# A change to a kernel

A Trainium2 kernel in raw Bass. Each change is traced through the code before it is run; then its result is given, and at the end why.

## The inputs

From the reference program:

~~~python
D_MODEL = 2048
BATCH = 1
SEQ = 256
DEPTH = 2
N_MEM = 256
EPS = 1e-6
N_EVEN = (DEPTH + 1) // 2
N_ODD = DEPTH // 2
SB_HEADS = 4
SB_HEAD_DIM = 256
SB_WIDTH = SB_HEADS * SB_HEAD_DIM
SB_BLOCK = 128
SB_MASK_VALUE = -1e4
POOL_WINDOWS = (2, 4, 8, 16)
POOL_GROUPS = len(POOL_WINDOWS)
POOL_WIDTH = D_MODEL - SB_WIDTH
POOL_GROUP_DIM = POOL_WIDTH // POOL_GROUPS
EVEN_IN = 3 * SB_WIDTH + POOL_WIDTH
GLA_HEADS = 4
GLA_KEY_DIM = D_MODEL // 2
GLA_VAL_DIM = D_MODEL
GLA_HK = GLA_KEY_DIM // GLA_HEADS
GLA_HV = GLA_VAL_DIM // GLA_HEADS
GLA_GATE_RANK = 16
GLA_GATE_NORMALIZER = 16.0
GLA_CHUNK = 64
ODD_IN = 2 * GLA_KEY_DIM + 2 * GLA_VAL_DIM + GLA_GATE_RANK
X_HEADS = 4
X_HEAD_DIM = D_MODEL // X_HEADS
D_FF = -(-8 * D_MODEL // (3 * 256)) * 256
kernel_name = "stickbreak_pool_gla_hybrid_trunk"
F32 = jnp.float32
_drawn_inputs = setup_inputs
def setup_inputs(seed: int = 0) -> dict:
    key = jax.random.key(seed)
    ks = jax.random.split(key, 20)
    def nrm(k, shape, fan_in):
        return jax.random.normal(k, shape, F32) * (fan_in ** -0.5)
    D = D_MODEL
    return {
        "x": jax.random.normal(ks[0], (BATCH, SEQ, D), F32),
        "mem": jax.random.normal(ks[1], (BATCH, N_MEM, D), F32),
        "norms": 1.0 + 0.1 * jax.random.normal(ks[2], (DEPTH, 6, D), F32),
        "mem_norm": 1.0 + 0.1 * jax.random.normal(ks[3], (D,), F32),
        "even_w_in": nrm(ks[4], (N_EVEN, D, EVEN_IN), D),
        "pool_w": nrm(ks[5], (N_EVEN, POOL_GROUPS, POOL_GROUP_DIM, POOL_GROUP_DIM), POOL_GROUP_DIM),
        "pool_scale": 1.0 + 0.1 * jax.random.normal(ks[6], (N_EVEN, POOL_WIDTH), F32),
        "even_w_out": nrm(ks[7], (N_EVEN, D, D), D),
        "odd_w_in": nrm(ks[8], (N_ODD, D, ODD_IN), D),
        "gla_gate_w": nrm(ks[9], (N_ODD, GLA_GATE_RANK, GLA_KEY_DIM), GLA_GATE_RANK),
        "gla_gate_b": 0.1 * jax.random.normal(ks[10], (N_ODD, GLA_KEY_DIM), F32),
        "gla_gnorm": 1.0 + 0.1 * jax.random.normal(ks[11], (N_ODD, GLA_HV), F32),
        "odd_w_out": nrm(ks[12], (N_ODD, GLA_VAL_DIM, D), GLA_VAL_DIM),
        "xattn_wq": nrm(ks[13], (DEPTH, D, D), D),
        "xattn_wk": nrm(ks[14], (DEPTH, D, D), D),
        "xattn_wv": nrm(ks[15], (DEPTH, D, D), D),
        "xattn_wo": nrm(ks[16], (DEPTH, D, D), D),
        "ffn_w_gate": nrm(ks[17], (DEPTH, D, D_FF), D),
        "ffn_w_up": nrm(ks[18], (DEPTH, D, D_FF), D),
        "ffn_w_down": nrm(ks[19], (DEPTH, D_FF, D), D_FF),
    }
def setup_inputs(seed=0):
    import zlib
    import numpy as np
    out = dict(_drawn_inputs(seed))
    spreads = {}
    factors = {}
    for name, (base, spread) in spreads.items():
        noise = np.random.default_rng([zlib.crc32(name.encode()), seed]).standard_normal(out[name].shape)
        drawn = base * np.exp(spread * noise) if base else spread * noise
        out[name] = __import__('jax').numpy.asarray(drawn.astype(out[name].dtype))
    for name, factor in factors.items():
        out[name] = (out[name] * factor).astype(out[name].dtype)
    return out
~~~

## The kernel

This version passes the check below. Parts that the changes do not touch are left out, as marked.

~~~python
from collections import namedtuple
from contextlib import ExitStack
import concourse.bass as bass
from concourse import mybir
F32 = mybir.dt.float32
F32R = mybir.dt.float32r
ALU = mybir.AluOpType
ACT = mybir.ActivationFunctionType
AX_X = mybir.AxisListType.X
P = 128
NB = 512
EPS = 1e-6
MASKED = -1e4
CHUNK = 2048
W_SLOTS = 4
HALF = CHUNK // 2
WIDE = 5
# ... lines 18 to 21 left out
def build(nc, x, mem, norms, mem_norm, even_w_in, pool_w, pool_scale, even_w_out, odd_w_in, gate_w,
          gate_b, gnorm, odd_w_out, wq, wk, wv, wo, w_gate, w_up, w_down, out):
    T, D = x.shape
    MT = T // P
    KT = D // P
    FF = w_gate.shape[2]
    FT = FF // P
    LAYERS = norms.shape[0]
    SBH, SBD = 4, 256
    SBW = SBH * SBD
    GH, GK, GV, CH = 4, 256, 512, 64
# ... lines 33 to 42 left out
        for summed in seven:
# ... lines 44 to 69 left out
    for l in range(LAYERS):
# ... lines 71 to 90 left out
        stage(f"pre_x{l}", rounds=2)
# ... lines 92 to 95 left out
        stage(f"x_out{l}", (False, True))
        stage(f"pre_ff{l}", rounds=2)
        stage(f"gu{l}", (False,) + (True,) * (STRIPS - 1), rounds=STRIPS, taken=False)
        stage(f"down{l}", rows=FT)
    TURNS = ["pre_x0", "pre_ff0", "pre_mix1", "pre_x1", "pre_ff1"]
    NORMS = [f"{n}{l}" for l in range(LAYERS) for n in ("pre_mix", "pre_x", "pre_ff")]
    POSTS = [f"{n}{l}" for l in range(LAYERS) for n in ("mix_out", "x_out", "down")]
# ... lines 103 to 109 stand in the diff
        return 16 * (RELOADS.index(name) + 1)
    def turn_counts(name, i):
        pl, k = (plan["gla_qk_end"], 0) if name == "gla_qk" and i else (plan[name], i)
        return pl["r"] + k, pl["rf"] + k
    def roots_until(pre):
        return 2 if pre == "mem_norm" else 4 + 4 * (TURNS.index(pre) + 1)
    def strip_of(name, i=0):
        return plan[name]["strips"][i]
    def sums_used(name, i):
        return strip_of(name, i).c + 6 + W_SLOTS
    def cut(w, s):
        return w.rearrange("(s k p) n -> s p k n", s=4, p=P)[s]
    with ExitStack() as ctx:
# ... lines 123 to 132 left out
        def sem(name):
            return ctx.enter_context(nc.semaphore(name))
        KB = 1024
# ... lines 136 to 140 left out
        xres = sb("xres", [MT, D])
# ... lines 142 to 147 left out
        pre_gain = place("pre_gain", [D], F32, stage_at)
        gain = place("gain", [D], F32, area + 48 * KB)
# ... lines 150 to 164 left out
        xg = place("xg", [MT, D], F32, area + 16 * KB)
        hx = place("hx", [MT, D], F32, area + 32 * KB)
# ... lines 167 to 205 left out
        rstd = sb("rstd", [MT])
# ... lines 207 to 211 left out
        half = sb("half", [8])
# ... lines 213 to 222 left out
        ps = ctx.enter_context(nc.psum_tensor("ps", [P, 8, NB], F32))
        kv_dram = nc.dram_tensor("kv_scratch", (LAYERS, 2, P, KT * T), F32, kind="Internal").ap()
        x_dram = nc.dram_tensor("x_scratch", (P, MT * D), F32, kind="Internal").ap()
# ... lines 226 to 228 left out
        snaps_added = sem("snaps_added")
        prod_done = sem("prod_done")
        mid_taken = sem("mid_taken")
        sums_done = sem("sums_done")
# ... lines 233 to 239 stand in the diff
        m0_done = sem("m0_done")
        bank_free = [sem(f"bank_free{i}") for i in range(8)]
        work_full = [None] * WORK + [sem(f"work_full{i}") for i in range(WORK, 8)]
        x_in = sem("x_in")
        x_again = sem("x_again")
# ... lines 245 to 260 left out
        down_done = sem("down_done")
        xs_ready = sem("xs_ready")
        x_final = sem("x_final")
        y_scaled = sem("y_scaled")
# ... lines 265 to 270 stand in the diff
        jit_done = sem("jit_done")
        z_done = sem("z_done")
        z_masked = sem("z_masked")
        l_done = sem("l_done")
# ... lines 275 to 301 left out
        def stepper(eng, s):
            n = [0]
            def then(ins):
                n[0] += 1
                ins.then_inc(s, 1)
                eng.wait_ge(s, n[0])
# ... lines 308 to 314 left out
        def last_quad(st):
            if st.g is None:
                return [[(2, 3, (m0_done, st.a + 2))], [(3, 3, (w_used, st.c + 8 + W_SLOTS))]]
            return [[(0, 2, (m0_done, st.a + 1)), (2, 3, (m0_done, st.a + 2))],
                    [(1, 2, (w_used, st.c + 9 + W_SLOTS)), (3, 3, (w_used, st.c + SUMMED + W_SLOTS))]]
        def last_rows(l):
            down, n0 = plan[f"down{l}"], 5 * l
            first = [(WORK + n, n, (down_done, n0 + n + 1)) for n in range(4)]
            if l < LAYERS - 1:
                done = (w_used, down["c"] + FT + W_SLOTS)
# ... lines 325 to 330 left out
        def _(sp):
            def load(n, src):
# ... lines 333 to 340 left out
                if n >= WIDE:
                    summed, count = slot_free[n - WIDE]
                    sp.wait_ge(add_done if summed else lo_done, count)
# ... lines 344 to 346 left out
                sp.dma_start(dst, src).then_inc(wide_full[n % WIDE], 16)
# ... lines 348 to 358 left out
            def memory(b):
                cols = slice(b * NB, (b + 1) * NB)
                sp.dma_start(memx[:, 0, cols], mem[0:P, cols]).then_inc(mem_in[b], 16)
# ... lines 362 to 372 left out
                    strips("gla_qk", odd_w_in)
                    strips("gla_v", odd_w_in, 2 * GH * GK)
                    strips("gla_r", odd_w_in, 2 * GH * GK + GH * GV)
                    strips("mix_out1", odd_w_out)
# ... lines 377 to 382 left out
            for i, (m, cols) in enumerate(out_parts):
                sp.wait_ge(x_final, i + 1)
                sp.dma_start(out[m * P:(m + 1) * P, cols], xres[:, m, cols]).then_inc(y_out, 16)
            sp.wait_ge(y_out, 16 * len(out_parts))
        @block.gpsimd
        def _(pool):
            then = stepper(pool, pool_step)
            def load_gain(row):
                pool.dma_start(gain[:], row.partition_broadcast(P)).then_inc(gain_in, 16)
            def load_pre_gain(row):
                pool.dma_start(pre_gain[:], row.partition_broadcast(P)).then_inc(pre_gain_in, 16)
# ... lines 394 to 396 left out
            nc.gpsimd.memset(half[:], -0.5).then_inc(consts_done, 1)
# ... lines 398 to 404 left out
            def roots(ms, dst=rstd):
                for m in ms:
                    n_roots[0] += 1
                    pool.wait_ge(var_done, n_roots[0])
                    nc.gpsimd.tensor_tensor(dst[:, m:m + 1], var[:, m:m + 1], half[:, 0:1], ALU.pow)\
# ... lines 410 to 413 left out
            def spill_x(xs):
                for m in range(MT):
                    pool.wait_ge(x_done, xs - 1 + m)
                    pool.dma_start(x_dram[:, m * D:(m + 1) * D], xres[:, m, :]).then_inc(x_kept, 16)
# ... lines 418 to 424 stand in the diff
            pool.wait_ge(h_done, 2)
            pool.wait_ge(work_full[7], plan[f"mk{LAYERS - 1}"]["rf"] + 2)
            for s_kv in kv_out:
# ... lines 428 to 453 left out
            for l in range(LAYERS):
                if l == 0:
                    load_pre_gain(norms[0, 2])
                    pool.wait_ge(w_used, sums_used("sb_vu", 1))
                    pool.dma_start(xres[:], x.rearrange("(m p) n -> p m n", p=P)).then_inc(x_again, 16)
                    pool.wait_ge(bank_free[7], plan["pool_map"]["r"] + 2)
                    load_gain(norms[0, 1])
                else:
# ... lines 462 to 468 left out
                            .then_inc(sc_done, 1)
                    pool.wait_ge(osq_done, 1)
                    nc.gpsimd.tensor_tensor(orstd[:], ovar[:], half[:], ALU.pow).then_inc(oroot_done, 1)
# ... lines 472 to 485 stand in the diff
                pool.dma_start(vx[:].rearrange("p m n -> p (m n)"), kv_dram[l, 1]).then_inc(kv_in, 16)
                pool.wait_ge(pv_done, 8 * (l + 1))
                load_pre_gain(norms[l, 4])
                load_gain(norms[l, 3])
                reload_x(f"x_out{l}", sums_used(f"x_out{l}", 1))
# ... lines 491 to 493 left out
                reload_x(f"gu{l}", sums_used(f"gu{l}", STRIPS - 1))
                if l < LAYERS - 1:
                    pool.wait_ge(work_full[7], plan[f"gu{l}"]["rf"] + STRIPS)
# ... lines 497 to 509 left out
        def _(act):
            then = stepper(act, act_step)
# ... lines 512 to 516 left out
            def hi(c, src):
                act.wait_ge(w_used, c + 1)
                nc.scalar.activation(w_hi[:, c % W_SLOTS, :], src, ACT.Copy).then_inc(hi_done, 2)
            def split(st, s):
                hi(st.c + s, landed(st.n + s))
            def split_halves(st, s):
                c = st.c + s
                act.wait_ge(w_used, c + 1)
                src = landed(st.n + s)
                for h in range(2):
                    part = slice(h * HALF, (h + 1) * HALF)
                    nc.scalar.activation(w_hi[:, c % W_SLOTS, part], src[:, part], ACT.Copy).then_inc(hi_done, 1)
            nothing = lambda: None
# ... lines 530 to 547 left out
            def rest8(st, before_6=nothing, before_7=nothing):
                split(st, 4)
                split(st, 5)
                before_6()
                split(st, 6)
                before_7()
                split(st, 7)
# ... lines 555 to 596 left out
            def token_hi(name):
                s_sum, s_hi, _ = sums_of(name)
                act.wait_ge(sums_done, SUM_STAGES.index(name) + 1)
# ... lines 600 to 633 left out
            def transposed(name, dst, nxt, before_5=nothing, second=nothing, scale=None, pre=None, at_lead=nothing,
                           before_8=nothing, before_9=nothing, at_end=nothing, behind_left=nothing):
                pl = plan[name]
                def first_use():
                    if scale is not None:
                        act.wait_ge(rstd_done, roots_until(pre))
# ... lines 640 to 688 left out
            def turn(st, last, nxt, summed=False):
                early = len(last[1]) > 1
                square_parts(0, last[0])
                if summed:
                    split_halves(st, 0)
                    square_parts(1, last[1][:1])
                else:
                    square_parts(1, last[1][:early])
                    split_halves(st, 0)
                split_halves(st, 1)
                round_transposes(nxt, 0)
                split_halves(st, 2)
                square_parts(1, last[1][early:])
                split_halves(st, 3)
                round_transposes(nxt, 1)
                def new_x():
                    for m in range(MT):
                        xs_squared[0] += 1
                        act.wait_ge(x_done, xs_squared[0])
                        square_x(m)
                return new_x
            def output(name, st_next, nxt):
                st, st1 = plan[name]["strips"]
                rest8(st)
                left_squares = lambda: (square_banks([(0, 0)], 0), square_banks([(1, 0)], 1))
                def take_right():
                    for m in range(MT):
                        if m == 0:
                            act.wait_ge(m0_done, st.a + 2)
                        else:
                            act.wait_ge(w_used, st.c + 8 + W_SLOTS)
                        cols, bank = slice(NB, 2 * NB), ps[:, 2 + m, :]
                        nc.scalar.activation(y[:, m, cols], bank, ACT.Copy)
                        nc.scalar.activation(hx[:, m, cols], bank, ACT.Square, accum_out=ssq_part[:, m, 1:2])                            .then_inc(bank_free[2 + m], 1)
                if st1.g is None:
                    lead(st1, left_squares, lambda: (square_banks([(2, 1)], 0), square_banks([(3, 1)], 1)))
                    rest8(st1, before_7=lambda: (square_banks([(0, 2)], 0), square_banks([(1, 2)], 1)))
                else:
                    lead(st1, left_squares, take_right, lambda: token_hi(name))
                    rest11(st1, y[:, 0, 3 * NB:], y[:, 1, 3 * NB:])
                return turn(st_next, last_quad(st1), nxt, st1.g is not None)
# ... lines 730 to 751 left out
            first = strip_of("mk0")
# ... lines 753 to 789 left out
            for l in range(LAYERS):
# ... lines 791 to 822 left out
                else:
# ... lines 824 to 902 left out
                    nxt = strip_of("mix_out1")
# ... lines 904 to 914 left out
                late = output(f"mix_out{l}", strip_of(f"xq{l}"), f"pre_x{l}")
# ... lines 916 to 939 left out
                late = output(f"x_out{l}", strip_of(f"gu{l}"), f"pre_ff{l}")
                pl = plan[f"gu{l}"]
                gu = pl["strips"]
# ... lines 943 to 970 left out
                jit0 = l * FT
# ... lines 972 to 985 left out
                more = l < LAYERS - 1
                last = last_rows(l)
                if more:
                    late = turn(strip_of("gla_qk"), last, f"pre_mix{l + 1}")
# ... lines 990 to 993 left out
        def _(dve):
            then = stepper(dve, dve_step)
            def src_of(n):
                return wide[n % WIDE][:]
            def split(st, s, halves=None):
                c, at_slot = st.c + s, (st.c + s) % W_SLOTS
                src = src_of(st.n + s)
# ... lines 1001 to 1013 left out
            def add(out, a, b):
# ... lines 1015 to 1017 left out
            nothing = lambda: None
# ... lines 1019 to 1045 left out
            def rest8(st, before_5=nothing, before_7=nothing, before_6=nothing):
                split(st, 4)
                before_5()
                split(st, 5)
                before_6()
                split(st, 6)
                before_7()
                split(st, 7)
# ... lines 1054 to 1067 left out
            def snaps_to_banks(st, q_sb, p5_sb):
                dve.wait_ge(snap, 5 * st.g + 5)
                nc.vector.tensor_tensor(ps[:, 3, :], ps[:, 3, :], p5_sb, ALU.add).then_inc(snaps_added, 1)
                dve.wait_ge(w_used, st.c + 6 + W_SLOTS)
                nc.vector.tensor_tensor(ps[:, 2, :], ps[:, 2, :], q_sb, ALU.add).then_inc(snaps_added, 1)
# ... lines 1073 to 1084 left out
            def token_adds(name):
                s_sum = sums_of(name)[0]
                def first():
                    if name == "sb_qk":
                        dve.wait_ge(w_used, sums_used("mv1", 1))
# ... lines 1090 to 1096 left out
                def second():
# ... lines 1098 to 1103 left out
            def token_lo(name):
                s_sum, s_hi, s_lo = sums_of(name)
                dve.wait_ge(sums_hi, SUM_STAGES.index(name) + 1)
# ... lines 1107 to 1116 left out
            def gain_ready(kind=0):
                gains[kind] += 1
                dve.wait_ge((gain_in, pre_gain_in)[kind], 16 * gains[kind])
            def normed(m, src, g):
                nc.vector.scalar_tensor_tensor(out=y[:, m, :], in0=src[:, m, :], scalar=rstd[:, m:m + 1],
                                               in1=g[:], op0=ALU.mult, op1=ALU.mult).then_inc(h_done, 1)
# ... lines 1123 to 1135 left out
            def take_m1(st, q, dst, scale=None):
                def run():
                    dve.wait_ge(w_used, st.c + 4 * q + 4 + W_SLOTS)
                    src = ps[:, 2 * q + 1, :]
# ... lines 1140 to 1143 left out
            def transposed(name, dst, nxt, before_6=nothing, second=nothing, scale=None, at_lead=nothing,
                           before_7=nothing, before_9=nothing):
                pl, before_5 = plan[name], before_6
                for i, st in enumerate(pl["strips"]):
# ... lines 1148 to 1156 left out
                    if st.g is None:
                        first_sums, other_sums = token_adds(name)
# ... lines 1159 to 1166 left out
                    before_5 = take_last if i else lambda: (take_last(), second())
                return before_5
            def natural(st, dst, col, nxt, before_5=nothing, before_7=nothing, before_1=nothing, at_end=nothing,
                        scale=None, before_3=nothing):
                right = slice(col + NB, col + 2 * NB)
                if st.g is None:
                    rest8(st, before_5, take_m1(st, 0, dst[:, 1, col:col + NB], scale))
                    lead(nxt, before_1, take_m1(st, 1, dst[:, 1, right], scale))
                    at_end()
                    return
                rest11(st, before_5, before_7)
                lead(nxt, before_1, lambda: (before_3(), right_banks(st, (dst[:, 0, right], dst[:, 1, right]), scale)))
# ... lines 1179 to 1197 stand in the diff
                n_parts[0] += 1
                dve.wait_ge(part_done, n_parts[0])
# ... lines 1200 to 1206 stand in the diff
                                                ALU.mult, ALU.add).then_inc(var_done, 1)
                        n_roots[0] += 1
                    else:
                        then(nc.vector.tensor_reduce(ssq[:, m:m + 1], ssq_part[:, m, :], AX_X, ALU.add))
# ... lines 1211 to 1221 stand in the diff
                early = len(last[1]) > 1
                for k, (b, n, _) in enumerate(last[0]):
                    if summed and k == 0:
                        first_bank(0)
# ... lines 1226 to 1238 stand in the diff
                if summed:
                    first_bank(1)
                if known:
                    split(st, 1, (0, 1))
                rest_transposes(nxt, 0)
                if not known:
                    split(st, 1, (0, 1))
                    split(st, 2, (0, 1))
# ... lines 1247 to 1274 stand in the diff
                    def run():
                        for m in range(MT):
                            if m == 0:
# ... lines 1278 to 1322 stand in the diff
                    if scale is None:
                        dve.wait_ge(hi_ev, e0 + k + 1)
                        sl = slice(first_tile + 2 * k, first_tile + 2 * k + 2)
                        nc.vector.tensor_tensor(act_lo[:, sl, :], ps[:, b, :].rearrange("p (k t) -> p k t", t=T),
# ... lines 1327 to 1337 left out
            first = strip_of("mk0")
# ... lines 1339 to 1341 left out
            dve.sem_inc(bank_free[4], 1)
# ... lines 1343 to 1383 left out
            for l in range(LAYERS):
                if l == 0:
# ... lines 1386 to 1394 left out
                    def soft_plus():
                        dve.wait_ge(l_done, 1)
                        nc.vector.scalar_tensor_tensor(out=sp_t[:], in0=zs[:], scalar=0.0, in1=sp_t[:],
                                                       op0=ALU.max, op1=ALU.add).then_inc(sp_done, 1)
                    natural(vu_strips[0], vu, 0, vu_strips[1], take_k, band_less_one, soft_plus)
                    def log_weights():
                        for h in range(SBH):
# ... lines 1402 to 1405 left out
                            dve.sem_inc(bank_free[WORK + h], 1)
# ... lines 1407 to 1415 left out
                else:
                    def gate_rank():
# ... lines 1418 to 1429 left out
                        nc.vector.tensor_scalar(vec[:, 16:24], vec[:, 8:16], -1.0, None, ALU.mult).then_inc(gw_done, 1)
                    def rank_scaled():
# ... lines 1432 to 1435 left out
                        dve.sem_inc(bank_free[4], 1)
# ... lines 1437 to 1471 left out
                    def state_keys():
                        dve.wait_ge(e_done, 3)
                        nc.vector.tensor_tensor(kt_, kt_, flat(gla_e), ALU.mult).then_inc(e_used, 1)
# ... lines 1475 to 1510 left out
                    def normed_heads():
                        dve.wait_ge(oroot_done, 1)
                        dve.wait_ge(gnorm_in, 16)
                        for h in range(GH):
                            for m in range(MT):
                                cols = slice(h * GV, (h + 1) * GV)
# ... lines 1517 to 1525 left out
                    def last_gate(m):
                        times_gate(m, 1, slice(3 * NB, 4 * NB)).then_inc(o_done, 1)
                    dve.wait_ge(r_done, MT)
                    nxt = strip_of("mix_out1")
# ... lines 1530 to 1534 left out
                    split(nxt, 0)
                    first_gates(1)
                    split(nxt, 1)
                    rest_transposes("gla_t", 0)
                    split(nxt, 2)
                    last_gate(1)
# ... lines 1541 to 1548 stand in the diff
                    nc.vector.tensor_scalar(xs_less, rst, -XD ** -0.5, None, ALU.mult).then_inc(xs_ready, 1)
                take_q = transposed(f"xq{l}", qx, strip_of(f"x_out{l}"), late, second=score_scales)
                def largest(h):
                    dve.wait_ge(work_full[WORK + h], plan[f"x_s{l}"]["rf"] + 1)
                    then(nc.vector.tensor_reduce(xden[:, h, :], ps[:, WORK + h, :].rearrange("p (m t) -> p m t", t=T),
                                                 AX_X, ALU.max))
                    nc.vector.tensor_tensor(xmax[:, h, :], xden[:, h, :], xs_less, ALU.mult)\
                        .then_inc(max_done, MT)
                def shares(h):
                    dve.wait_ge(exp_done, (l * XH + h) * MT + 2)
                    then(nc.vector.reciprocal(xrec[:, h, :], xden[:, h, :]))
                    for m in range(MT):
                        nc.vector.tensor_scalar(px[:, h, m, :], px[:, h, m, :], xrec[:, h, m:m + 1], None, ALU.mult)\
# ... lines 1562 to 1571 left out
                largest(2)
                take_pt(1)
                shares(2)
                largest(3)
# ... lines 1576 to 1583 stand in the diff
                    dve.wait_ge(bank_free[m], gu[0].u + 2)
                    if m == 0:
                        dve.wait_ge(m0_done, gu[0].a + 2)
                    else:
                        dve.wait_ge(w_used, gu[0].c + 8 + W_SLOTS)
                    nc.vector.scalar_tensor_tensor(out=nat[:, 0, m, :], in0=ps[:, 2 + m, :],
                                                   scalar=rst[:, m:m + 1], in1=nat[:, 1, m, :],
                                                   op0=ALU.mult, op1=ALU.mult).then_inc(bank_free[2 + m], 1)
                def gather(i):
                    right_banks(gu[i], (q_sb[:], p5_sb[:]))
                    dve.wait_ge(work_full[7], pl["rf"] + i)
                    for m, up in enumerate((q_sb, p5_sb)):
                        dve.wait_ge(bank_free[m], gu[i].u + 2)
                        dve.wait_ge(bank_free[2 + m], gu[i].u + 2)
# ... lines 1598 to 1600 left out
                first_sums, other_sums = token_adds(f"gu{l}")
# ... lines 1602 to 1608 left out
                jit0 = l * FT
                def jit(s):
                    dve.wait_ge(jit_hi, jit0 + s + 1)
                    nc.vector.tensor_tensor(act_lo[:, s % 4, :], mid[:, s, :], act_hi[:, s % 4, :].bitcast(F32),
                                            ALU.subtract).then_inc(jit_done, 1)
# ... lines 1614 to 1618 left out
                    lo(down["c"] + s, src_of(down["n"] + s))
                more = l < LAYERS - 1
                for s in range(4, FT):
                    jit(s)
# ... lines 1623 to 1637 stand in the diff
                for m, banks in enumerate(last_rows(l)):
                    for b, n, _ in banks:
                        squared()
                        if n == 3:
                            then(nc.vector.tensor_reduce(ssq[:, m:m + 1], ssq_part[:, m, :], AX_X, ALU.add))
                            root(m)
                        ins = scaled_y(b, m, n)
                    then(ins)
                    root_ready()
                    for m_out, cols in out_parts:
                        if m_out == m:
                            nc.vector.scalar_tensor_tensor(out=xres[:, m, cols], in0=y[:, m, cols],
                                                           scalar=rstd[:, m:m + 1], in1=xres[:, m, cols],
                                                           op0=ALU.mult, op1=ALU.add).then_inc(x_final, 1)
        @block.tensor
        def _(pe):
            pe.sem_inc(w_used, W_SLOTS)
            for b in range(8):
                pe.sem_inc(bank_free[b], 1)
            def mm(dst, lhs, rhs, start=True, stop=True, loose=False):
                return nc.tensor.matmul(dst, lhs, rhs, start=start, stop=stop, skip_group_check=loose)
            def skip(b, pl, k=0):
                pe.wait_ge(bank_free[b], pl["r"] + k + 1)
                pe.sem_inc(bank_free[b], 1)
                pe.sem_inc(work_full[b], 1)
# ... lines 1663 to 1669 left out
            def quad_by_tile(st, q, ready=None, transpose_m=None, at_end=None):
                c, use = st.c + 4 * q, st.u + 1
                for m in range(MT):
                    pe.wait_ge(bank_free[2 * q + m], use)
                    for s in range(4):
# ... lines 1675 to 1680 left out
                        for parts in (HI_HI, LO_HI, HI_LO):
                            for k in range(4):
                                if m == 0 and k % 2 == 0 and parts is not LO_HI:
                                    pe.wait_ge(hi_done if parts is HI_HI else lo_done, 2 * (c + s) + k // 2 + 1)
                                last = part_of(4 * s + k, m, (c + s) % W_SLOTS, k, ps[:, 2 * q + m, :], parts)
                        if m == MT - 1:
                            last.then_inc(w_used, 1)
                        elif s == 3:
                            last.then_inc(m0_done, 1)
            def quad(st, q, after_first=None, ready=None):
# ... lines 1691 to 1693 left out
                for s in range(4):
# ... lines 1695 to 1699 left out
                    for ms in ((0, 1),) if s < 3 else ((0,), (1,)):
                        for parts in (HI_HI, LO_HI, HI_LO):
                            if parts is HI_LO:
                                pe.wait_ge(lo_done, 2 * (c + s + 1))
                            for k in range(4):
                                for m in ms:
                                    last = part_of(4 * s + k, m, (c + s) % W_SLOTS, k, ps[:, 2 * q + m, :], parts)
                        if ms == (0,):
                            last.then_inc(m0_done, 1)
                    last.then_inc(w_used, 1)
            def product(c, lhs, bank, start=False, lhs_lo=None):
                for a, w in ((lhs[0], w_hi), (lhs[1], w_hi), (lhs[0], w_lo)):
                    pe.wait_ge(lo_done if w is w_lo else hi_done, 2 * (c + 1))
                    if a is lhs[1] and lhs_lo is not None:
                        pe.wait_ge(*lhs_lo)
                    for k in range(4):
                        cols = slice(k * NB, (k + 1) * NB)
# ... lines 1717 to 1722 left out
            def strip11(st, name, after_0=None, after_3=None, after_9=None, after_6=None, after_7=None, at_end=None):
                c, snaps = st.c, 5 * st.g
                _, s_hi, s_lo = sums_of(name)
# ... lines 1726 to 1762 left out
                for j in range(7, SUMMED):
# ... lines 1764 to 1770 left out
                    if j == 9 and after_9 is not None:
                        after_9()
            def transpose_quad(name, i, q):
# ... lines 1774 to 1776 left out
                for k in range(4):
                    b = WORK + 2 * q + k // 2
                    if k % 2 == 0:
                        pe.wait_ge(bank_free[b], turns + 1)
                    for m in range(MT):
                        ins = nc.tensor.transpose(ps[:, b, (k % 2) * T + m * P:(k % 2) * T + (m + 1) * P],
# ... lines 1783 to 1793 stand in the diff
                                                      src[:, m, (4 * b + k) * P:(4 * b + k + 1) * P], ident[:])
# ... lines 1795 to 1801 stand in the diff
                    pe.wait_ge(bank_free[WORK + s], src["r"] + m + 2)
                quad_by_tile(pl["strips"][0], 0, ready, turned)
            def transposed(name, source=None, sums_at=None, after_first=None, inside=(None,) * 3):
                pl = plan[name]
                for i, st in enumerate(pl["strips"]):
                    def turned(q, i=i):
                        return lambda: transpose_quad(name, i, q)
                    if st.g is None:
# ... lines 1810 to 1815 left out
            def output(name, nxt, opened=False, ready=None):
                first, second = plan[name]["strips"]
                if not opened:
                    quad(first, 0, ready=ready)
                quad(first, 1)
                if second.g is None:
                    quad(second, 0)
                    quad_by_tile(second, 1, at_end=next_norm(nxt))
                else:
                    strip11(second, name, at_end=next_norm(nxt))
# ... lines 1826 to 1850 left out
            for l in range(LAYERS):
# ... lines 1852 to 2032 left out
                gu = pu["strips"]
# ... lines 2034 to 2054 left out
                jit0 = l * FT
# ... lines 2056 to 2082 left out
                for s in range(4, FT - 4):
                    row_ready(s)
                    for m in range(MT):
                        last = row(s, m)
# ... lines 2087 to 2090 left out
                for n in range(4):
                    for s in last_three:
                        if n == 0:
                            row_ready(s)
                        last = row(s, 0, ns=(n,))
# ... lines 2096 to 2130 left out
~~~

## The check

Each version is built for the chip and then run in the instruction-level simulator with its race detector on. The run must end, and the outputs must be finite and agree with the reference within bounds. A version can fail by a data race, a semaphore race, a deadlock, NaN or inf, wrong values, a read of memory that it has not written, or a refusal by the build. The simulator fills memory that was never written with NaN and refuses most reads of bytes that still belong to an earlier tile.

## Change 1, to the kernel above

~~~diff
--- before.py
+++ after.py
@@ -103,7 +103,7 @@
     SUM_STAGES = ["mk0", "sb_qk", "xq0", "x_out0", "gu0", "gla_qk", "mix_out1", "xq1", "x_out1", "gu1"]
     OUT_SUMMED = ["x_out0", "gla_qk", "mix_out1", "x_out1"]
     SPILLS = ["x_out0", "gu0", "gla_qk", "x_out1", "gu1"]
-    RELOADS = ["x_out0", "gu0", "gla_qk", "mix_out1", "x_out1", "gu1"]
+    RELOADS = ["x_out0", "gu0", "mix_out1", "x_out1", "gu1"]
     def kept_count(name):
         return 32 * (SPILLS.index(name) + 1)
     def back_count(name):
@@ -233,7 +233,7 @@
         sums_hi = sem("sums_hi")
         sums_ready = sem("sums_ready")
         x_kept = sem("x_kept")
-        x_back = sem("x_back")
+        x_back = [sem(f"x_back{m}") for m in range(MT)]
         hi_done = sem("hi_done")
         lo_done = sem("lo_done")
         w_used = sem("w_used")
@@ -265,6 +265,8 @@
         var_done = sem("var_done")
         rstd_done = sem("rstd_done")
         h_done = sem("h_done")
+        h_left = sem("h_left")
+        x_left = sem("x_left")
         x_done = sem("x_done")
         hi_ev = sem("hi_ev")
         jit_hi = sem("jit_hi")
@@ -418,7 +420,8 @@
             def reload_x(kept, used):
                 pool.wait_ge(x_kept, kept_count(kept))
                 pool.wait_ge(w_used, used)
-                pool.dma_start(xres[:].rearrange("p m n -> p (m n)"), x_dram).then_inc(x_back, 16)
+                for m in range(MT):
+                    pool.dma_start(xres[:, m, :], x_dram[:, m * D:(m + 1) * D]).then_inc(x_back[m], 16)
             roots([0, 1], rst_mem)
             load_gain(norms[0, 0])
             roots([0, 1])
@@ -472,14 +475,13 @@
                     pool.wait_ge(gnorm_used, 1)
                     load_gain(norms[1, 1])
                     load_pre_gain(norms[1, 2])
-                    reload_x("gla_qk", sums_used("gla_r", 1))
                     pool.wait_ge(o_done, MT)
                 for s_kv in kv_out:
                     pool.wait_ge(s_kv, 16)
                 if l:
                     reload_x("gla_qk", sums_used("mix_out1", 1))
                 turn_roots()
-                pool.wait_ge(h_done, 2 * NORMS.index(f"pre_x{l}") + 2)
+                pool.wait_ge(h_done, 2 * TURNS.index(f"pre_x{l}") + 4)
                 pool.dma_start(kx[:].rearrange("p k t -> p (k t)"), kv_dram[l, 0]).then_inc(kv_in, 16)
                 spill_x(2 * (3 * l + 1))
                 pool.wait_ge(w_used, sums_used(f"xq{l}", 1))
@@ -1179,19 +1181,16 @@
             def scaled_y(b, m, n):
                 cols = slice(n * NB, (n + 1) * NB)
                 return nc.vector.tensor_tensor(y[:, m, cols], ps[:, b, :], gain[:, cols], ALU.mult)
-            def scaled_h(b, m, n):
-                cols = slice(n * NB, (n + 1) * NB)
-                return nc.vector.tensor_tensor(hx[:, m, cols], ps[:, b, :], pre_gain[:, cols], ALU.mult)
-            def x_gained(m):
-                return nc.vector.tensor_tensor(xg[:, m, :], xres[:, m, :], pre_gain[:], ALU.mult)
-            def both_gains():
-                then(nc.vector.tensor_tensor(pre_gain[:], pre_gain[:], gain[:], ALU.mult))
-            def h_update(m):
-                nc.vector.scalar_tensor_tensor(out=hx[:, m, :], in0=hx[:, m, :], scalar=rstd[:, m:m + 1],
-                                               in1=xg[:, m, :], op0=ALU.mult, op1=ALU.add).then_inc(h_done, 1)
-            def x_update(m):
-                nc.vector.scalar_tensor_tensor(out=xres[:, m, :], in0=y[:, m, :], scalar=rstd[:, m:m + 1],
-                                               in1=xres[:, m, :], op0=ALU.mult, op1=ALU.add).then_inc(x_done, 1)
+            def new_x(m):
+                for half, done in ((slice(0, HALF), x_left), (slice(HALF, D), x_done)):
+                    nc.vector.scalar_tensor_tensor(out=xres[:, m, half], in0=y[:, m, half], scalar=rstd[:, m:m + 1],
+                                                   in1=xres[:, m, half], op0=ALU.mult, op1=ALU.add).then_inc(done, 1)
+            def new_h(m):
+                xs_done[0] += 1
+                for half, ready, done in ((slice(0, HALF), x_left, h_left), (slice(HALF, D), x_done, h_done)):
+                    dve.wait_ge(ready, xs_done[0])
+                    nc.vector.tensor_tensor(hx[:, m, half], xres[:, m, half], pre_gain[:, half], ALU.mult)\
+                        .then_inc(done, 1)
             n_parts = [0]
             xs_done = [0]
             def squared():
@@ -1200,7 +1199,7 @@
             def known_parts(m):
                 then(nc.vector.tensor_reduce(ssq[:, m:m + 1], ssq_part[:, m, 0:3], AX_X, ALU.add))
                 then(nc.vector.tensor_scalar(part[:, m:m + 1], ssq[:, m:m + 1], 1.0 / D, EPS, ALU.mult, ALU.add))
-            def turn(st, last, nxt, known=False, summed=False, x_ready=()):
+            def turn(st, last, nxt, known=False, summed=False, x_ready=((), ())):
                 def post_root(m):
                     if known:
                         nc.vector.tensor_scalar(var[:, m:m + 1], ssq_part[:, m, 3:4], 1.0 / D, part[:, m:m + 1],
@@ -1211,11 +1210,10 @@
                         root(m)
                 def free_bank(m, k):
                     b, n, _ = last[m][k]
-                    scaled_y(b, m, n).then_inc(bank_free[b], 1)
+                    then(scaled_y(b, m, n))
+                    dve.sem_inc(bank_free[b], 1)
                 def first_bank(m):
                     squared()
-                    b, n, _ = last[m][0]
-                    scaled_h(b, m, n)
                     free_bank(m, 0)
                     if summed:
                         known_parts(m)
@@ -1226,13 +1224,14 @@
                         continue
                     squared()
                     if k < len(last[0]) - 1:
-                        scaled_h(b, 0, n)
                         free_bank(0, k)
                 post_root(0)
-                then(scaled_h(b, 0, n))
+                free_bank(0, len(last[0]) - 1)
+                for ready in x_ready[0]:
+                    dve.wait_ge(*ready)
                 root_ready()
-                h_update(0)
-                free_bank(0, len(last[0]) - 1)
+                new_x(0)
+                new_h(0)
                 if early and not summed:
                     first_bank(1)
                 split(st, 0, (0, 1))
@@ -1247,28 +1246,22 @@
                 for _ in last[1][early:]:
                     squared()
                 post_root(1)
-                for b, n, _ in last[1][early:]:
-                    ins = scaled_h(b, 1, n)
-                then(ins)
+                for k in range(early, len(last[1])):
+                    free_bank(1, k)
                 if known:
                     split(st, 2, (0, 1))
+                for ready in x_ready[1]:
+                    dve.wait_ge(*ready)
                 root_ready()
-                h_update(1)
+                new_x(1)
+                new_h(1)
                 split(st, 3, (0, 1))
-                for k in range(early, len(last[1])):
-                    free_bank(1, k)
                 rest_transposes(nxt, 1)
-                for ready in x_ready:
-                    dve.wait_ge(*ready)
-                x_update(0)
-                xs_done[0] += 2
-                dve.wait_ge(x_done, xs_done[0] - 1)
-                x_update(1)
                 def late():
                     x_root(0)
                     x_root(1)
                 return late
-            def output(name, st_next, nxt, x_ready, x_again_ready=()):
+            def output(name, st_next, nxt, x_ready):
                 strips = plan[name]["strips"]
                 first, second = strips
                 def scale(i, q):
@@ -1278,45 +1271,30 @@
                                 dve.wait_ge(m0_done, strips[i].a + q + 1)
                             else:
                                 dve.wait_ge(w_used, strips[i].c + 4 * q + 4 + W_SLOTS)
-                            scaled_h(2 * q + m, m, 2 * i + q)
                             scaled_y(2 * q + m, m, 2 * i + q).then_inc(y_scaled, 1)
                     return run
-                def x_first():
-                    gain_ready(1)
-                    for f in x_ready:
-                        dve.wait_ge(*f)
-                    x_gained(0)
-                def x_second():
-                    x_gained(1)
-                    gain_ready()
-                    both_gains()
+                gain_ready(1)
                 if second.g is None:
-                    rest8(first, x_first, x_second)
+                    rest8(first, nothing, gain_ready)
                     lead(second, scale(0, 0), scale(0, 1))
                     rest8(second, before_7=scale(1, 0))
                     for m in range(MT):
                         dve.wait_ge(bank_free[m], second.u + 2)
                         dve.wait_ge(bank_free[2 + m], second.u + 1)
                         known_parts(m)
-                    return turn(st_next, last_quad(second), nxt, True)
+                    return turn(st_next, last_quad(second), nxt, True, x_ready=x_ready)
                 first_sums, other_sums = token_adds(name)
-                x_first()
-                then(x_gained(1))
-                def gains_ready():
-                    gain_ready()
-                    both_gains()
                 def scale_right():
                     for m in range(MT):
                         dve.wait_ge(bank_free[2 + m], second.u + 1)
                         cols = slice(NB, 2 * NB)
-                        then(nc.vector.tensor_tensor(hx[:, m, cols], y[:, m, cols], pre_gain[:, cols], ALU.mult))
                         nc.vector.tensor_tensor(y[:, m, cols], y[:, m, cols], gain[:, cols], ALU.mult)
-                rest8(first, first_sums, gains_ready, other_sums)
+                rest8(first, gain_ready, other_sums, first_sums)
                 lead(second, scale(0, 0), nothing, lambda: token_lo(name))
                 rest11(second, before_7=scale_right, before_9=lambda: snaps_to_banks(second, y[:, 0, 3 * NB:], y[:, 1, 3 * NB:]))
                 for m in range(MT):
                     dve.wait_ge(bank_free[m], second.u + 1)
-                return turn(st_next, last_quad(second), nxt, True, True, x_again_ready)
+                return turn(st_next, last_quad(second), nxt, True, True, x_ready)
             def rest_tiles(name, banks, first_tile, scale=None):
                 e0 = hi_ev_at[name]
                 for k, b in enumerate(banks):
@@ -1541,8 +1519,8 @@
                     split(nxt, 3)
                     rest_transposes("gla_t", 1)
                 late = output(f"mix_out{l}", strip_of(f"xq{l}"), f"pre_x{l}",
-                              ((x_again, 16) if l == 0 else (x_back, back_count("gla_qk")),),
-                              ((x_back, back_count("mix_out1")),) if l else ())
+                              [((x_again, 16) if l == 0 else (x_back[m], back_count("mix_out1")),)
+                               for m in range(MT)])
                 def score_scales():
                     root_ready()
                     nc.vector.tensor_scalar(xs_scale, rst, XD ** -0.5, None, ALU.mult).then_inc(xs_ready, 1)
@@ -1576,8 +1554,8 @@
                 shares(3)
                 take_pt(3)
                 rest_tiles(f"x_pv{l}", [k % 4 for k in range(8)], 0)
-                late = output(f"x_out{l}", strip_of(f"gu{l}"), f"pre_ff{l}", (),
-                              ((x_back, back_count(f"x_out{l}")),))
+                late = output(f"x_out{l}", strip_of(f"gu{l}"), f"pre_ff{l}",
+                              [((x_back[m], back_count(f"x_out{l}")),) for m in range(MT)])
                 pl = plan[f"gu{l}"]
                 gu = pl["strips"]
                 def times_up(m):
@@ -1623,15 +1601,10 @@
                     lo(down["c"] + s, src_of(down["n"] + s))
                     if s == FT - 12:
                         gain_ready()
-                        dve.wait_ge(x_back, back_count(f"gu{l}"))
+                        for m in range(MT):
+                            dve.wait_ge(x_back[m], back_count(f"gu{l}"))
                     if more and s == FT - 12:
                         gain_ready(1)
-                        x_gained(0)
-                    if more and s == FT - 11:
-                        dve.wait_ge(jit_done, jit0 + 32)
-                        x_gained(1)
-                    if more and s == FT - 10:
-                        both_gains()
                 if more:
                     late = turn(strip_of("gla_qk"), last_rows(l), f"pre_mix{l + 1}")
                     continue
@@ -1783,11 +1756,14 @@
                                                   nat[:, q, m, k * P:(k + 1) * P], ident[:])
                     if k % 2:
                         ins.then_inc(work_full[b], 1)
-            def transposes(name, ready_sem, n0, src=hx):
+            def transposes(name, ready_sem, n0, src=hx, left_sem=None):
                 pl = plan[name]
                 def run(m):
-                    pe.wait_ge(ready_sem, n0 + m + 1)
                     for b in range(4):
+                        if b == 0 and left_sem is not None:
+                            pe.wait_ge(left_sem, n0 - 2 + m + 1)
+                        elif b == 2 or b == 0:
+                            pe.wait_ge(ready_sem, n0 + m + 1)
                         emptied(WORK + b, pl, m)
                         for k in range(4):
                             ins = nc.tensor.transpose(ps[:, WORK + b, k * P:(k + 1) * P],
@@ -1795,7 +1771,7 @@
                         ins.then_inc(work_full[WORK + b], 1)
                 return run
             def next_norm(pre):
-                return transposes(pre, h_done, 2 * NORMS.index(pre))
+                return transposes(pre, h_done, 2 * (TURNS.index(pre) + 1), hx, h_left)
             def opening(name, source, turned):
                 pl, src = plan[name], plan[source]
                 def ready(s, m):
~~~

### Trace

**1. Hunks in order.**
- `RELOADS` drops "gla_qk". `x_back` becomes one semaphore per m.
- `h_left` and `x_left` are new semaphores.
- `reload_x` issues two DMAs, one per m, into `xres[:, m, :]`.
- Pool drops the reload after `gla_r` and rewrites one `h_done` count.
- DVE removes `scaled_h`, `x_gained`, `both_gains`, `h_update` and `x_update`. It adds `new_x` and `new_h`, which work on halves of `xres` and `hx`.
- `turn` moves `free_bank`, now `then` plus `sem_inc(bank_free[b])`, and waits on `x_ready[m]`.
- `output` moves `gain_ready` and the token sums.
- Call sites pass x_ready per m, and the down loop loses its `xg` work.
- PE `transposes` waits on `h_left` for b = 0 and on `ready_sem` for b = 2. `next_norm` counts from `TURNS`.

**2. Reload counts.** Does `back_count` match the calls? In pool order they are: l=0 x_out0, gu0; l=1 mix_out1 (spilled under the name "gla_qk"), x_out1, gu1. Each adds 16 to `x_back[0]` and 16 to `x_back[1]`. The counts are 16, 32, 48, 64, 80, and the new list gives the same. Each reload is waited for by DVE before the next spill, and `reload_x` waits for that spill through `x_kept`. So no two loads share a semaphore in flight, which is the mixing of completions the Trainium skill's DMA page warns of.

**3. x_dram.** Could the spill of pre_ff0 overwrite DRAM that a reload still reads? `spill_x` for m=0 waits for `x_done` 3. `new_x(0)` produces that after `x_back[0]` reaches 16. The m=1 reload may still be reading, but it reads columns D to 2D, and the spill writes 0 to D. Spill m=1 waits for `x_done` 4, after `x_back[1]`. The ranges are disjoint.

**4. x_done and x_left.** `new_x(m)` gives one increment to each. `xs_done[0]` rises by one per `new_h`, so the first turn waits for 1, then 2, pre_ff0 for 3, 4, and pre_ff1 for 9, 10. Pool's `spill_x(2 * (3 * l + 1))` waits for 1, 2 at l=0 and 7, 8 at l=1; pre_x1 is the fourth turn, so these agree. Readers that wait on `x_done` alone (spill, `square_x`) also read the left half. Its write precedes on the same DVE, whose queue the PSUM page calls strict FIFO. That alone is issue order. However, `new_h` itself waits `x_left` only after both updates were issued, so it does not order the readers. The remaining support is in-order completion. The passing code leans on it where only the last of several `scaled_y` is waited for (`then(ins)` in the final row loop, then `y` read whole). The Trainium skill's statement of one in-order DVE pipeline, draining after every op, agrees. The left write, issued first and of equal length, ends before the right.

**5. Read after write on DVE.** Does `new_x` see stale `y`? The last `y` pieces come through `then(scaled_y(...))`. Earlier pieces (from `scale`, `scale_right`) precede those waits and `known_parts`' waits. `rstd` comes through `root_ready()`. `new_h` waits for `x_left` before reading the left half, and for `x_done` before the right half. The DVE page's warning about missing same-engine waits is met.

**6. h_done, h_left.** `normed` gives `h_done` 2 for pre_mix0 and no `h_left`. `next_norm("pre_x0")`: n0 = 2*(0+1) = 2, left wait 2-2+0+1 = 1, ready wait 3. pre_mix1: n0 = 6, left 5, ready 7. pre_ff1: n0 = 10, left 9 and 10, ready 11 and 12. These match two per turn. Pool: pre_x0 gives 4 and pre_x1 gives 2*3+4 = 10, as before. Tiles b = 0, 1 read columns 0 to 1023, exactly `HALF`; b = 2, 3 read the rest, after `ready_sem`. Without `left_sem`, b = 0 waits for `ready_sem` as before.

**7. turn, by shape.**
- mix_out0: `last_quad` gives one entry per m, `early` False. m=0: `squared`, `post_root(0)`, `free_bank(0, 0)`, then `new_x`. m=1: the range is (0, 1), one bank.
- Summed: two entries. `first_bank(0)` takes k=0; k=1 is squared and freed after the root. `first_bank(1)` takes the first of m=1, and `range(1, 2)` the other.
- pre_mix1: four entries for m=0, with k=0..2 freed in the loop and k=3 after. m=1 has `early` 1 (its rows are left out): `first_bank(1)` frees k=0, and the rest are freed after the root.

Every bank is freed once. Each `scaled_y` follows the `squared()` wait for that bank, so ACT and DVE do not meet on it. The `sem_inc` is a sequencer operation, but `then` waited for the read first.

**8. Deadlock on the new x wait.** DVE now waits for `x_back[0]` before `new_x(0)`, with splits still to come. Pool's reload of mix_out1 waits for `w_used` at strip.c+6+W_SLOTS. `snaps_to_banks` waits for `st.c + 6 + W_SLOTS` on DVE inside `rest11`, already passed. Pool issues the reload before `turn_roots()`, and needs nothing from this turn for it. x_out has the same order, up to left-out lines 491-493. For mix_out0, `x_again` hangs on sb_vu alone.

**9. gain waits.** Each output still calls `gain_ready(1)` and `gain_ready()` once, and the down loop too, with `gain_ready(1)` only `if more`. In mix_out0 `gain_ready(1)` moves ahead of `rest8`, but `load_pre_gain(norms[0, 2])` is issued before pool's waits for sb_vu. In x_out both loads follow `pv_done`, and the summed path already asked for pre_gain at its start. `rest8(first, gain_ready, other_sums, first_sums)` by signature is before_5, before_7, before_6, so first_sums still precedes other_sums, ahead of `lead` where ACT's `token_hi` needs them.

**10. Lost order at mix_out1.** The removed reload held DVE until gla_r's sums were used. Could `first_sums` now overwrite sums PE still reads? It runs after split 5 of mix_out1. ACT's `hi` for that chunk waits for `w_used` c+6; with W_SLOTS = 4 granted at the start, chunk c+1 of mix_out1 has been consumed, past all of gla_r. The DVE split must follow that high part; its own wait is in left-out lines 1001-1013. At x_out the sums follow the spill through a wait in left-out lines 1090-1096, unchanged.

**11. Lifetimes.** `pre_gain` is now read up to `new_h(1)`. Its next loads follow `gnorm_used`, `pv_done` or later stages, all behind `h_done` through the PE transposes. `hx` is written later than by `scaled_h`. ACT's `take_right` scratch in `hx` ends at `bank_free[2 + m]`, which `scale_right` waits for. The dropped `jit_done` wait guarded `xg`, which printed code no longer writes.

**12. Values.** xres' = y·gain·rstd + xres, and hx = xres'·pre_gain. The old form had the same value with the products distributed. All operands are fp32 SBUF or one PSUM input, so each is legal on DVE.

**13. Weighing.** No printed line shows a fault. The riskiest new access is PE reading the left half of `hx` early; `pe.wait_ge(left_sem, n0 - 2 + m + 1)` closes it. Remaining doubt lies in left-out aliases of mix_out1's sums. The forecast is a pass.

Verdict before the run: it passes the check (chance of passing: 82 in 100).

### Result

The version passed the check. It also gave the right result on a Trainium2 chip.

## Why change 1 passed

A near version failed with a semaphore race:

~~~text
SemaphoreRace: DVE (I-5824) waits for semaphore $114 x_back >= 16, which can be met by Pool (I-1259) (incremented it to 16) and also by Pool (I-1260) (incremented it to 32): on hardware the wait may pass after either.
~~~

From that version to this one (the hunks that bear on the fault; 2 others are left out):

~~~diff
--- before.py
+++ after.py
@@ -104,9 +104,9 @@
     OUT_SUMMED = ["x_out0", "gla_qk", "mix_out1", "x_out1"]
     SPILLS = ["x_out0", "gu0", "gla_qk", "x_out1", "gu1"]
-    RELOADS = ["x_out0", "gu0", "gla_qk", "mix_out1", "x_out1", "gu1"]
+    RELOADS = ["x_out0", "gu0", "mix_out1", "x_out1", "gu1"]
     def kept_count(name):
         return 32 * (SPILLS.index(name) + 1)
     def back_count(name):
-        return 32 * (RELOADS.index(name) + 1)
+        return 16 * (RELOADS.index(name) + 1)
     def turn_counts(name, i):
         pl, k = (plan["gla_qk_end"], 0) if name == "gla_qk" and i else (plan[name], i)
@@ -234,5 +234,5 @@
         sums_ready = sem("sums_ready")
         x_kept = sem("x_kept")
-        x_back = sem("x_back")
+        x_back = [sem(f"x_back{m}") for m in range(MT)]
         hi_done = sem("hi_done")
         lo_done = sem("lo_done")
@@ -422,5 +422,5 @@
                 pool.wait_ge(w_used, used)
                 for m in range(MT):
-                    pool.dma_start(xres[:, m, :], x_dram[:, m * D:(m + 1) * D]).then_inc(x_back, 16)
+                    pool.dma_start(xres[:, m, :], x_dram[:, m * D:(m + 1) * D]).then_inc(x_back[m], 16)
             roots([0, 1], rst_mem)
             load_gain(norms[0, 0])
@@ -1522,5 +1520,5 @@
                     rest_transposes("gla_t", 1)
                 late = output(f"mix_out{l}", strip_of(f"xq{l}"), f"pre_x{l}",
-                              [((x_again, 16) if l == 0 else (x_back, back_count("mix_out1") - 16 * (1 - m)),)
+                              [((x_again, 16) if l == 0 else (x_back[m], back_count("mix_out1")),)
                                for m in range(MT)])
                 def score_scales():
@@ -1558,5 +1556,5 @@
                 rest_tiles(f"x_pv{l}", [k % 4 for k in range(8)], 0)
                 late = output(f"x_out{l}", strip_of(f"gu{l}"), f"pre_ff{l}",
-                              [((x_back, back_count(f"x_out{l}") - 16 * (1 - m)),) for m in range(MT)])
+                              [((x_back[m], back_count(f"x_out{l}")),) for m in range(MT)])
                 pl = plan[f"gu{l}"]
                 gu = pl["strips"]
@@ -1604,5 +1602,6 @@
                     if s == FT - 12:
                         gain_ready()
-                        dve.wait_ge(x_back, back_count(f"gu{l}"))
+                        for m in range(MT):
+                            dve.wait_ge(x_back[m], back_count(f"gu{l}"))
                     if more and s == FT - 12:
                         gain_ready(1)
~~~

The easiest place to break was splitting the x reload into two Pool DMAs and letting `new_x(0)` start before the m=1 half has landed. `.then_inc(x_back[m], 16)` keeps it right. Each half has its own semaphore, and `(x_back[m], back_count(f"x_out{l}"))` waits for exactly that half.

The near version sent both DMAs to one `x_back` and waited for `back_count(f"x_out{l}") - 16 * (1 - m)`. With its `32 * (RELOADS.index(name) + 1)`, x_out0 with m=0 gives 32 - 16 = 16. No other printed wait on `x_back` is for 16, so this is the message's `x_back >= 16`. I-1259 and I-1260, which bring it to 16 and then 32, are the m=0 and m=1 DMAs of the first reload. The message says the wait may pass after either, so reading `xres[:, 0, :]` was not tied to its own load.

The deciding rule is on the skill's DMA page (one semaphore per in-flight slot, because increments of two DMAs in flight mix), and the message agrees. Here each semaphore gains 16 per reload. The waits are 16, 32, 48, 64, 80 for x_out0, gu0, mix_out1, x_out1, gu1, and DVE consumes each before the next spill allows another reload. The near version on a chip: not run.

The trace in hindsight. The forecast was right. Step 2 decided it: it checked the counts 16 to 80 on each of `x_back[0]` and `x_back[1]` and cited the mixing of completions, which is the near version's fault. Step 13 named another access, the left half of `hx`, as riskiest; its counts in step 6 recount correctly.

Step 4 rested on inference for readers that wait on `x_done` alone: the skill's Vector page calls the DRAIN no data-visibility fence. The run raised no race there and the chip result was right. Steps 7, 8 and 10 rested partly on left-out lines. The result settles that no deadlock or wrong sums arise for these inputs.

To carry over. When one DMA is split into parts whose consumer starts on the first part, check that each part has its own semaphore, or that the later part's increment is ordered after the first part's increments or after the wait, since otherwise an intermediate count on a shared one does not say which part landed. Then recount every wait that used the old total.
